# A change to a kernel

A Trainium2 kernel in raw Bass. Each change is traced through the code before it is run; then its result is given, and at the end why.

## The inputs

From the reference program:

~~~python
D_MODEL = 1024
BATCH = 1
SEQ = 256
DEPTH = 2
CHUNK = 64
N_A_LAYERS = DEPTH // 2
N_B_LAYERS = DEPTH - N_A_LAYERS
GMLP_BLOCK = 128
GMLP_WIDTH = D_MODEL
GMLP_GROUPS = 8
GMLP_GROUP_DIM = GMLP_WIDTH // GMLP_GROUPS
N_HEADS = 16
HEAD_DIM = D_MODEL // N_HEADS
LEFT_CHUNKS = 8
BAND = (LEFT_CHUNKS + 1) * CHUNK
PAD = LEFT_CHUNKS * CHUNK
REL_CLIP = 128
REL_SIZE = 2 * REL_CLIP + 1
D_FF = ((8 * D_MODEL // 3 + 127) // 128) * 128
CONV_WIDTH = 3
EPS = 1e-6
NEG_INF = -1e30
HEAD_DIM_2 = 64
N_HEADS_2 = D_MODEL // HEAD_DIM_2
FOX_HEADS = N_HEADS_2 // 2
SWA_HEADS = N_HEADS_2 - FOX_HEADS
SWA_KV_HEADS = max(1, SWA_HEADS // 4)
SWA_WINDOW = 128
Q_BLOCK = 128
DSA_HEADS = N_HEADS_2
DSA_KV_HEADS = max(1, DSA_HEADS // 4)
IDX_HEADS = 8
IDX_DIM = 64
DSA_TOPK_MAX = 256
D_FF_2 = 2816
N_EXPERTS = 8
TOP_K = 2
D_FF_EXPERT = 1408
ROPE_THETA = 10000.0
NORM_EPS = 1e-6
N_EVEN = (DEPTH + 1) // 2
N_ODD = DEPTH // 2
EVEN_IN = sum(EVEN_SPLITS)
ODD_IN = sum(ODD_SPLITS)
def setup_inputs(seed=0):
    out = dict(first_inputs(seed))
    for name, value in second_inputs(seed + 1).items():
        if name != "x":
            out[name + "_2"] = value
    return out
def setup_inputs(seed=0):
    import zlib
    import numpy as np
    out = dict(_drawn_inputs(seed))
    spreads = {}
    factors = {'a_v_norm_g': 3.639,
     'a_b_s': 3.695,
     'kv_norm_g': 4.077,
     'b_norm_g': 8.0,
     'f_conv_b': 3.828,
     'e_norm_mix_2': 3.711,
     'e_sinks_2': 6.449,
     'o_norm_mix_2': 3.004,
     'o_router_b_2': 20.397,
     'o_norm_ffn_2': 3.457}
    for name, (base, spread) in spreads.items():
        noise = np.random.default_rng([zlib.crc32(name.encode()), seed]).standard_normal(out[name].shape)
        drawn = base * np.exp(spread * noise) if base else spread * noise
        out[name] = __import__('jax').numpy.asarray(drawn.astype(out[name].dtype))
    for name, factor in factors.items():
        out[name] = (out[name] * factor).astype(out[name].dtype)
    return out
~~~

## The kernel

This version passes the check below. Parts that the changes do not touch are left out, as marked.

~~~python
from contextlib import ExitStack
import concourse.bass as bass
from concourse import mybir
F32 = mybir.dt.float32
F32R = mybir.dt.float32r
I32 = mybir.dt.int32
U32 = mybir.dt.uint32
ALU = mybir.AluOpType
ACT = mybir.ActivationFunctionType
AXX = mybir.AxisListType.X
P = 128
D = 1024
S = 256
NT = S // P
KT = D // P
DH = 64
NH = D // DH
FF = 2816
FK = FF // P
FE = 1408
NE = 8
W = 512
SLOT = 2048
RAW = 6
SPL = 3
AHEAD = 2
EXP = 18
EPS = 1e-6
NEG = -1e30
GONE = -3e38
E_IN = 2312
O_IN = 2120
E_ORDER = (3, 4, 0, 1, 2)
# ... lines 34 to 59 left out
def chunks_of(n, order=None):
    return [(c * W, min(W, n - c * W)) for c in order or range((n + W - 1) // W)]
def slots_of(kt, w):
    if kt * w <= SLOT:
        return [kt]
    return ([kt % 4] if kt % 4 else []) + [4] * (kt // 4)
ADA = 24
class Plan:
    def __init__(self):
# ... lines 69 to 81 stand in the diff
                    self.width.append(SLOT)
                    self.q.append(None)
# ... lines 84 to 108 stand in the diff
        begin("moe")
        for _ in range(NE):
            expert()
        begin("spare")
        add([SLOT] * AHEAD)
# ... lines 114 to 116 left out
        self.s_of = [s for s, q in enumerate(self.q) if q is not None]
# ... lines 118 to 120 left out
    def up(self, name, k=1):
        self.n[name] = self.n.get(name, 0) + k
        return self(name)
# ... lines 124 to 134 left out
def build_program(nc, x_in, cols_in, rows_in, vg_in, fg1_in, fg_in, pos_in, ws_in, toep_in, rw_in, stream_in, out):
    PL = Plan()
    AT, QAT = PL.at, PL.qat
    ctx = ExitStack()
    with ctx:
# ... lines 140 to 142 left out
        def sem(name):
            if name not in sems:
                sems[name] = ctx.enter_context(nc.semaphore(name))
            return sems[name]
        h = sb("h", [P, NT, D])
        tok = sb("tok", [P, 3 * NT * D])
        xhi = sb("xhi", [P, KT, S], F32R)
        xlo = sb("xlo", [P, KT, S], F32R)
        raw = sb("raw", [P, RAW, SLOT])
        whi = sb("whi", [P, SPL, SLOT], F32R)
        wlo = sb("wlo", [P, SPL, SLOT], F32R)
        gates = sb("gates", [P, 2, D])
        ident = sb("ident", [P, P])
        ones = sb("ones", [P, P])
# ... lines 157 to 162 left out
        scl2 = sb("scl", [P, 2, 2, KT])
        shf2 = sb("shf", [P, 2, 2, KT])
        gcol = sb("gcol", [P, 2, 2, KT])
        cs = sb("cs", [P, KT])
        acc = sb("acc", [P, W])
        st = sb("st", [P, 64])
# ... lines 169 to 171 left out
        ps = ctx.enter_context(nc.psum_tensor("ps", [P, 8, 512], F32))
# ... lines 173 to 184 left out
        with nc.sbuf_tensor("ahi", [P, FK, S], F32R) as ahi, nc.sbuf_tensor("alo", [P, FK, S], F32R) as alo:
            pass
        af = sb("attn_scratch", [P, FK * S])[:, :]
        lf = sb("head_scratch", [P, FK * S])[:, :]
        TA, TB, TC = (tok[:, n * NT * D:(n + 1) * NT * D].rearrange("p (t d) -> p t d", t=NT) for n in range(3))
        te = tok[:, 0:NT * E_W].rearrange("p (t d) -> p t d", t=NT)
        to = tok[:, 0:NT * O_IN].rearrange("p (t d) -> p t d", t=NT)
        xT_c = tok[:, 2 * NT * D:3 * NT * D].rearrange("p (k s) -> p k s", k=KT)
# ... lines 193 to 199 stand in the diff
        SM_C, PT_C = (sm_0, sm_1, two_of(tok[:, 0:768])), (two_of(tok[:, 1024:1792]), two_of(tok[:, 2048:2816]))
        SM_E, PT_E = (sm_0, sm_1, two_of(tok[:, 0:768])), (two_of(tok[:, 5376:6144]), two_of(tok[:, E_W:E_W + 768]))
        SM_O, PT_O = (sm_0, sm_1, two_of(tok[:, 0:768])), (two_of(tok[:, 5376:6144]), two_of(tok[:, O_IN:O_IN + 768]))
# ... lines 203 to 221 left out
        left = af[:, 2944:3456].rearrange("p (t k) -> p t k", t=NT)
# ... lines 223 to 244 left out
        EVEN = ([head(fqT[:, hh], fkT[:, hh], te[:, :, E_FV + hh * DH:E_FV + (hh + 1) * DH],
# ... lines 246 to 254 left out
        parts = lambda t: slice(t * P, t * P + (t + 1) * P)
        def turned_before(name):
            return sum(n % 2 for s, _, n in PL.ada if s < AT[name])
        def wait_lo(eng, q, i=None, per=0):
            eng.wait_ge(sem("lo_done"), PL.s_of[q] + 1 if i is None else i * per + (PL.s_of[q] + 1))
# ... lines 260 to 315 left out
            g.wait_ge(sem("h_added"), 4)
# ... lines 317 to 320 left out
        def _(pe):
# ... lines 322 to 324 left out
            def mm3(o, xh, xl, wh, wl, start, stop):
                pe.matmul(o, xh, wh, start=start, stop=False)
                pe.matmul(o, xh, wl, start=False, stop=False)
                return pe.matmul(o, xl, wh, start=False, stop=stop)
# ... lines 329 to 333 left out
                    pe.wait_ge(sem("acc_free"), T("acc", 1))
# ... lines 335 to 350 left out
                            last.then_inc(sem("t0_done"), 1)
                        if mid is not None and t == 0:
                            mid(j)
                    last.then_inc(sem("w_used"), 1)
# ... lines 355 to 359 left out
            def proj(width, early=False, mid=None, after=None):
                def second_half(j, k):
                    if k > 4 and late_x[0]:
                        pe.wait_ge(sem("x_ready"), T.up("x_ready", 2))
                        late_x[0] = False
                product(width, KT, xhi, xlo, at_slot=second_half, early=early, mid=mid, after=after)
# ... lines 366 to 375 left out
            def tail(src, wait=None):
                pe.wait_ge(sem("tr_free"), T("tr"))
                for t in range(NT):
                    if t and wait:
                        wait()
                    for k in range(4):
                        last = pe.transpose(trb(k // 2)[:, k % 2, t * P:(t + 1) * P], src[:, t, k * P:(k + 1) * P], ident[:, :])
                        if t and k % 2:
                            last.then_inc(sem("tr"), 1)
                            T.up("tr")
                for r in range(2):
                    pe.wait_ge(sem("tr_free"), T("tr", 1))
                    for t in range(NT):
                        for k in range(2):
                            kk = 4 + 2 * r + k
                            last = pe.transpose(trb(r)[:, k, t * P:(t + 1) * P], src[:, t, kk * P:(kk + 1) * P], ident[:, :])
                    last.then_inc(sem("tr"), 1)
                    T.up("tr")
            def rounds(srcs, first=0):
                for r in range(0, len(srcs), 2):
                    n = first + r // 2
                    if T.n.get("tr", 0) - (n > 0) > 0:
                        pe.wait_ge(sem("tr_free"), T("tr", 1 if n else 0))
                    for k in range(r, min(r + 2, len(srcs))):
                        for t in range(NT):
                            src = srcs[k](t)
# ... lines 402 to 407 stand in the diff
            def x_ready():
                pe.wait_ge(sem("x_ready"), T.up("x_ready", 2))
                late_x[0] = True
            def transposes(n, i=None):
                pe.wait_ge(sem("tok_ready"), T.up("tok_ready"))
                pe.wait_ge(sem("tr_free"), T("tr"))
                for f in range(n):
                    for t in range(NT):
                        last = pe.transpose(ps[:, 6 + f // 2, (f % 2) * S + t * P:(f % 2) * S + (t + 1) * P],
                                            ab[:, t, f * P:(f + 1) * P], ident[:, :])
                last.then_inc(sem("tr"), 1)
                T.up("tr")
            block_of = lambda src, k: (lambda t: src[:, t, k * P:(k + 1) * P])
            two = lambda src, r: rounds([block_of(src, 2 * r), block_of(src, 2 * r + 1)], first=r)
            def lead(slots):
                def after(j):
                    if j == slots - 2:
                        pe.wait_ge(sem("acc_free"), T("acc"))
                        two(h, 0)
                        two(h, 1)
                return after
            def rest(n):
                def mid(j):
                    if j == 0:
                        pe.wait_ge(sem("h_added"), NT * n)
# ... lines 433 to 442 stand in the diff
                down(FK, lambda: transposes(n_tr), after)
            turned = [0]
            def ada_turn(s):
                if (s, turned[0] // (ADA // 2), 2 * (turned[0] % (ADA // 2)) + 1) not in PL.ada:
                    return
                if turned[0]:
                    pe.wait_ge(sem("ada_taken"), turned[0])
                pe.wait_ge(sem("lo_done"), s + 1)
                for j in range(4):
# ... lines 452 to 463 stand in the diff
                sc = chunk_n[0] % 2
                cols_made = turned_before(name)
                if cols_made:
                    pe.wait_ge(sem("ada_taken"), cols_made)
# ... lines 468 to 529 left out
                    pe.wait_ge(sem("acc_free"), 3)
# ... lines 531 to 533 left out
            def gated(r, at):
                def mid(j):
# ... lines 536 to 553 left out
            pe.wait_ge(sem("acc_free"), T("acc", 1))
            two(TA, 0)
            two(TA, 1)
            pe.wait_ge(sem("acc_free"), T("acc"))
            two(TA, 2)
            two(TA, 3)
# ... lines 560 to 576 stand in the diff
                    pe.matmul(ps[:, 5, 8:16], tri[:, :], lgt[:, 1, :], start=False, stop=True).then_inc(sem("cum_psum"), 1)
            def window_heads(j):
                if j == 0:
# ... lines 580 to 583 left out
            def fox_heads(j):
                if j == 0:
                    pe.wait_ge(sem("fox_ready"), 1)
                    pe.wait_ge(sem("acc_free"), T("acc"))
                    rounds([te_of(E_FQ + hh * DF, DF) for hh in range(8)], first=3)
                else:
                    rounds([te_of(E_FK + hh * DF, DF) for hh in range(8)], first=7)
            proj(width[2], after=sums)
            proj(width[3], after=window_heads)
            proj(width[4], after=fox_heads)
# ... lines 594 to 614 stand in the diff
                    pe.wait_ge(sem("ix_read"), u - 3)
                r0 = ih % 2 * DH
                pe.matmul(ps[:, 2 + u % 4, 0:(t + 1) * P], iqT[r0:r0 + DH, ih // 2, t * P:(t + 1) * P],
# ... lines 618 to 624 left out
            pe.wait_ge(sem("tr_free"), T("tr"))
            pe.wait_ge(sem("acc_free"), T("acc"))
# ... lines 627 to 629 left out
            pe.wait_ge(sem("tr_free"), T("tr"))
            pe.wait_ge(sem("acc_free"), T("acc"))
# ... lines 632 to 680 left out
                    m.then_inc(sem("w_used"), 1)
# ... lines 682 to 701 left out
                    m.then_inc(sem("w_used"), 1)
# ... lines 703 to 723 left out
            pe.sem_inc(sem("w_used"), AHEAD)
# ... lines 725 to 752 left out
        def _(act):
            T = Tally()
            act.dma_start(ws, ws_in.rearrange("o g i j -> i (o g) j")).then_inc(sem("ws_landed"), 16)
            act.dma_start(gates[:, 0, :], fg1_in.to_broadcast([P, D])).then_inc(sem("fg1_landed"), 16)
# ... lines 757 to 763 left out
            def split(n, i=None, per=0):
                while pos[0] < min(n, top[0]):
                    q = pos[0]
                    pos[0] += 1
                    s = PL.s_of[q]
                    w = PL.width[s]
                    act.wait_ge(sem(f"landed{s % RAW}"), 16 * (s // RAW + 1) if i is None else i * (16 * (EXP // RAW)) + 16 * (s // RAW + 1))
                    if q >= SPL:
                        act.wait_ge(sem("w_used"), q - SPL + 1 if i is None else i * per + (q - SPL + 1))
                    act.activation(whi[:, q % SPL, 0:w], raw[:, s % RAW, 0:w], ACT.Copy).then_inc(sem("hi_done"), 1)
# ... lines 774 to 776 left out
                        act.wait_ge(sem("h_added"), T.up("h_added"))
                    act.activation(TA[:, t, :], src[:, t, :], ACT.Square, accum_out=st[:, t:t + 1]).then_inc(sem("sq"), 1)
            def roots():
                for t in range(NT):
                    act.wait_ge(sem("ms"), T.up("ms"))
                    act.activation(st[:, 4 + t:5 + t], st[:, 2 + t:3 + t], ACT.Sqrt).then_inc(sem("rms"), 1)
            def stats(src, added=True):
                act.activation(st[:, 26:27], ones[:, 0:1], ACT.Sqrt)
                squares(src, added)
                roots()
            def tail(dst, scale=None, shift=None, rounds=range(4)):
                for r in rounds:
                    act.wait_ge(sem("tr"), T.up("tr"))
                    if scale is None:
                        act.activation(dst[:, 2 * r:2 * r + 2, :], trb(r % 2), ACT.Copy).then_inc(sem("tr_free"), 1)
                        continue
                    for j in range(2):
                        k = 2 * r + j
                        kw = {} if shift is None else dict(bias=shift[:, k:k + 1])
                        m = act.activation(dst[:, k, :], trb(r % 2)[:, j, :], ACT.Identity, scale=scale[:, k:k + 1], **kw)
                    m.then_inc(sem("tr_free"), 1)
            def copies(dsts, scale=1.0, first=0):
                for r, d in enumerate(dsts, first):
                    act.wait_ge(sem("tr"), T.up("tr"))
                    src = trb(r % 2)[0:d.shape[0], 0:d.shape[1], :]
                    act.activation(d, src, ACT.Copy, scale=scale).then_inc(sem("tr_free"), 1)
            chunk_n = [0]
            def next_pair(w=W):
                chunk_n[0] += 1
                return pair((chunk_n[0] - 1) % 2, w)
            def chunk(slots=2):
                used[0] += slots
                split(used[0] + AHEAD)
                act.wait_ge(sem("w_used"), used[0])
# ... lines 811 to 816 left out
                by_tile(dst, next_pair(), func).then_inc(sem("acc_free"), 1)
            def take(dst, func=ACT.Copy, w=W, scale=1.0, heads=None):
                chunk(len(slots_of(KT, w)))
                src = next_pair(w)
                if heads:
                    src = src.rearrange("p t (h d) -> p t h d", h=heads)
                act.activation(dst, src, func, scale=scale).then_inc(sem("acc_free"), 1)
            def residual(kt=KT):
                for _ in range(2):
                    used[0] += len(slots_of(kt, W))
                    split(used[0] + AHEAD)
                    next_pair()
                T.up("acc", 2)
            def residual_then(gain, kt=KT):
# ... lines 831 to 836 left out
                tail(xT_c, gain, rounds=(0, 1))
                split(used[0] + 2)
                T.up("acc", 2)
                squares(h)
                tail(xT_c, gain, rounds=(2, 3))
# ... lines 842 to 847 stand in the diff
                cb = C_CB + layer * 2 * FK
                def evac(first=False):
                    chunk()
                    if not first:
                        act.wait_ge(sem("tr"), T("tr", -1))
                    by_tile(ab, next_pair(), ACT.Copy).then_inc(sem("tok_ready"), 1)
                def convolve(j):
                    act.wait_ge(sem("tr"), T.up("tr"))
                    act.wait_ge(sem("conv_used"), T("conv_used"))
                    for f in range(4):
                        c = (f % 2) + (f // 2) * FK + 2 * j
                        sc, bi = cols[:, cw + 4 * FK + c:cw + 4 * FK + c + 1], cols[:, cb + c:cb + c + 1]
                        m = act.activation(conv[:, f, :], ps[:, 6 + f // 2, (f % 2) * S:(f % 2 + 1) * S], ACT.Identity,
                                           scale=sc, bias=bi)
# ... lines 862 to 871 left out
            def evac_gated(m):
# ... lines 873 to 875 left out
                act.activation(sg[:, :, 0:m], next_pair(2 * m)[:, :, m:2 * m], ACT.Silu).then_inc(sem("silu"), 1)
                T.up("sg_used")
            def gated_ffn():
# ... lines 879 to 885 stand in the diff
                b, bg = T.n.get("att", 0), T.n.get("att", 0) // 2
                sc = chunk_n[0] % 2
# ... lines 888 to 897 left out
                def copy(p):
# ... lines 899 to 901 left out
                    act.activation(pT[p % 2][:, 1, :], ps[:, 7, 0:3 * P], ACT.Copy).then_inc(sem("att_c1"), 1)
                def hi(g):
                    act.wait_ge(sem("att_pv"), b + 2 * g + 2)
                    act.activation(xhi[:, 2 * g:2 * g + 2, :], ps[:, 2 * (1 - sc) + g % 2, :].rearrange("p (k s) -> p k s", k=2),
                                   ACT.Copy).then_inc(sem("att_oh"), 1)
# ... lines 907 to 926 left out
            for n in range(4):
# ... lines 928 to 937 left out
                if n == 1:
# ... lines 939 to 942 left out
                    act.wait_ge(sem("acc_free"), 2)
# ... lines 944 to 957 left out
            split(used[0] + AHEAD + 1)
            copies([kT[:, 2 * r:2 * r + 2, :] for r in range(2, 4)], first=2)
            take_scaled(TA[:, :, W:D])
            copies([qT[:, 2 * r:2 * r + 2, :] for r in range(4)], scale=DH ** -0.5)
# ... lines 962 to 980 stand in the diff
            act.activation(lgf[:, 3], lgf[:, 2], ACT.Ln).then_inc(sem("lgf_act"), 1)
            take(by_head(te[:, :, E_FQ:E_FK]), heads=8)
            split(used[0] + AHEAD + 1)
# ... lines 984 to 989 left out
            copies([skT], first=2)
            split(used[0] + AHEAD + 1)
            copies([fqT[:, 2 * r:2 * r + 2, :] for r in range(4)], scale=DH ** -0.5, first=3)
# ... lines 993 to 1007 stand in the diff
                    act.activation(ikd[:, :, 1, :], to[:, :, 2048:2112], ACT.Copy).then_inc(sem("kd_ready"), 1)
                if n == 2:
                    copies([iqT[:, 0:2, :], iqT[:, 2:4, :], ikT.unsqueeze(1)])
# ... lines 1011 to 1031 left out
            def take_gathered(between=lambda: None):
                for b in range(2):
# ... lines 1034 to 1036 left out
                    for k in range(4):
                        kk = 4 * b + k
                        m = act.activation(xg[:, kk, :], ps[:, 5 + 2 * b, k * P:(k + 1) * P], ACT.Identity,
                                           scale=scl2[:, 1, 1, kk:kk + 1], bias=shf2[:, 1, 1, kk:kk + 1])
# ... lines 1041 to 1045 left out
                act.wait_ge(sem("w_used"), i * EXP + used[0])
# ... lines 1047 to 1060 left out
                act.wait_ge(sem("w_used"), i * EXP + used[0])
# ... lines 1062 to 1106 left out
        def _(dve):
# ... lines 1108 to 1110 left out
            def link(ins):
                ins.then_inc(sem("dve"), 1)
                dve.wait_ge(sem("dve"), T.up("dve"))
            top = [QAT["end"]]
            seen = [0]
            def split(n, i=None, per=0):
                while pos[0] < min(n, top[0]):
                    q = pos[0]
                    pos[0] += 1
                    s = PL.s_of[q]
                    w = PL.width[s]
                    dve.wait_ge(sem("hi_done"), q + 1 if i is None else i * per + (q + 1))
                    dve.tensor_tensor(wlo[:, q % SPL, 0:w], raw[:, s % RAW, 0:w], whi[:, q % SPL, 0:w].bitcast(F32),
                                      ALU.subtract).then_inc(sem("lo_done"), 1)
                    if s + 1 < len(PL.kind) and PL.kind[s + 1] == "a":
                        modulate(s + 1)
# ... lines 1127 to 1151 left out
            def take_cols(n):
                while taken[0] < n:
                    ada_cols(taken[0])
                    taken[0] += 1
# ... lines 1156 to 1166 left out
                m.then_inc(sem("ada_taken"), 1)
            def chunk(wait=True, slots=2):
                used[0] += slots
                split(used[0] + AHEAD)
                if wait:
                    dve.wait_ge(sem("w_used"), used[0])
            def moments():
                for t in range(NT):
                    dve.wait_ge(sem("sq"), T.up("sq"))
                    dve.tensor_scalar(st[:, 2 + t:3 + t], st[:, t:t + 1], 1.0 / D, EPS, ALU.mult, ALU.add).then_inc(sem("ms"), 1)
            def inverses():
                for t in range(NT):
                    dve.wait_ge(sem("rms"), T.up("rms"))
                    dve.reciprocal(st[:, 6 + t:7 + t], st[:, 4 + t:5 + t]).then_inc(sem("rinv"), 1)
            def normalise(src, dst, gain=None, name="xn"):
                moments()
                for t in range(NT):
                    dve.wait_ge(sem("rms"), T.up("rms"))
                    link(dve.reciprocal(st[:, 28 + t:29 + t], st[:, 4 + t:5 + t]))
                    if gain is None:
                        m = dve.tensor_scalar(dst[:, t, :], src[:, t, :], st[:, 28 + t:29 + t], None, ALU.mult)
                    else:
                        m = dve.scalar_tensor_tensor(dst[:, t, :], src[:, t, :], st[:, 28 + t:29 + t], gain, ALU.mult, ALU.mult)
                    m.then_inc(sem(name), 1)
            def tail(src, rounds=range(4)):
                for r in rounds:
                    if used[0] and r % 2 == 0:
                        dve.wait_ge(sem("w_used"), used[0] - 1 + r // 2)
                    dve.wait_ge(sem("tr_free"), T.up("tr"))
                    x = src[:, 2 * r:2 * r + 2, :]
                    link(dve.tensor_copy(xhi[:, 2 * r:2 * r + 2, :], x))
                    dve.tensor_tensor(xlo[:, 2 * r:2 * r + 2, :], x, xhi[:, 2 * r:2 * r + 2, :].bitcast(F32), ALU.subtract)\
                        .then_inc(sem("x_ready"), 1)
            chunk_n = [0]
            def next_pair():
                chunk_n[0] += 1
                return (chunk_n[0] - 1) % 2
# ... lines 1204 to 1207 left out
            def add_h(pr_, n, t, gate=None):
                hs = h[:, t, n * W:(n + 1) * W]
                if gate is None:
                    return dve.tensor_tensor(hs, ps[:, 2 * pr_ + t, :], hs, ALU.add)
                tmp = TB[:, t, n * W:(n + 1) * W]
                link(dve.tensor_tensor(tmp, ps[:, 2 * pr_ + t, :], gates[:, gate, n * W:(n + 1) * W], ALU.mult))
                return dve.tensor_tensor(hs, tmp, hs, ALU.add)
            def residual(gate=None, kt=KT, lead=False):
                slots = len(slots_of(kt, W))
                chunk(slots=slots)
                pr_ = next_pair()
                for t in range(NT):
                    m = add_h(pr_, 0, t, gate)
                m.then_inc(sem("acc_free"), 1)
# ... lines 1222 to 1225 left out
                pr_ = next_pair()
                for t in range(NT):
                    if t == 0:
                        dve.wait_ge(sem("t0_done"), T.up("t0_done"))
                    else:
                        dve.wait_ge(sem("w_used"), used[0])
                    add_h(pr_, 1, t, gate).then_inc(sem("h_added"), 1)
# ... lines 1233 to 1238 stand in the diff
                moments()
                tail(xT_c, (2, 3))
                inverses()
            def conv_ffn(layer):
                n = FK // 2
                cw = C_CW + layer * 3 * 2 * FK
                def convolve(j):
                    dve.wait_ge(sem("conv_a"), T.up("conv_a"))
                    for tap, d in ((1, 1), (0, 2)):
                        for f in range(4):
                            c = cw + tap * 2 * FK + (f % 2) + (f // 2) * FK + 2 * j
                            o = conv[:, f, d:S]
                            src = ps[:, 6 + f // 2, (f % 2) * S:(f % 2 + 1) * S - d]
# ... lines 1252 to 1257 left out
                    dve.sem_inc(sem("tr_free"), 1)
# ... lines 1259 to 1262 left out
                    hi, lo = ahi[:, 2 * j:2 * j + 2, :], alo[:, 2 * j:2 * j + 2, :]
# ... lines 1264 to 1272 left out
                    dve.sem_inc(sem("acc_free"), 1)
# ... lines 1274 to 1280 left out
            def turn_in(j, f):
                dve.wait_ge(sem("tr"), T.up("tr"))
                src = trb(0)[:, 0:f, :]
                hi, lo = ahi[:, 2 * j:2 * j + f, :], alo[:, 2 * j:2 * j + f, :]
                link(dve.tensor_copy(hi, src))
                dve.tensor_tensor(lo, src, hi.bitcast(F32), ALU.subtract).then_inc(sem("a_ready"), 1)
                dve.wait_ge(sem("a_ready"), T.up("a_ready"))
                dve.sem_inc(sem("tr_free"), 1)
            def multiply(m, first=False):
                chunk(wait=False)
                pr_ = next_pair()
                dve.wait_ge(sem("silu"), T.up("silu"))
                if not first:
                    dve.wait_ge(sem("tr"), T("tr", -1))
                dve.tensor_tensor(ab[:, :, 0:m], pair(pr_, m), sg[:, :, 0:m], ALU.mult).then_inc(sem("tok_ready"), 1)
                dve.wait_ge(sem("tok_ready"), T.up("tok_ready"))
                dve.sem_inc(sem("acc_free"), 1)
                dve.sem_inc(sem("sg_used"), 1)
                T.up("acc")
            def gated_ffn(gate):
                n = FK // 2
                multiply(256, first=True)
                for j in range(n - 1):
                    multiply(256)
# ... lines 1305 to 1316 stand in the diff
                sc = chunk_n[0] % 2
                take_cols(turned_before(name))
                def mask(p):
# ... lines 1320 to 1322 left out
                    for u in (2 * p, 2 * p + 1):
                        first = st[:, 8 + u:9 + u] if units is EVEN and u >= 8 else -GONE
# ... lines 1325 to 1343 left out
                def lo(g):
# ... lines 1345 to 1415 left out
            dve.wait_ge(sem("acc_free"), 3)
# ... lines 1417 to 1420 left out
            dve.wait_ge(sem("acc_free"), 4)
# ... lines 1422 to 1435 left out
            T.up("acc", 2)
            T.up("tr", 8)
            dve.wait_ge(sem("bias_ready"), 1)
# ... lines 1439 to 1450 stand in the diff
            fb = rows[:, R_FB:R_FB + 8].unsqueeze(1).to_broadcast([P, NT, 8])
            link(dve.tensor_tensor(lgf[:, 0], te[:, :, E_FG:E_SQ], fb, ALU.add))
            link(dve.tensor_scalar(lgf[:, 1], lgf[:, 0], -1.0, None, ALU.mult))
            dve.tensor_tensor(lgf[:, 2], lgf[:, 0], lgf[:, 1], ALU.max).then_inc(sem("lgf"), 1)
            dve.wait_ge(sem("lgf_act"), 1)
            dve.tensor_scalar(lgf[:, 2], lgf[:, 1], 1.0, None, ALU.add).then_inc(sem("lgf"), 1)
            dve.wait_ge(sem("lgf_act"), 2)
            link(dve.tensor_scalar(lgf[:, 0], lgf[:, 0], 0.0, None, ALU.min))
            dve.tensor_tensor(lgf[:, 4], lgf[:, 0], lgf[:, 3], ALU.subtract).then_inc(sem("logf"), 1)
# ... lines 1460 to 1463 left out
            dve.sem_inc(sem("rope_done"), 1)
# ... lines 1465 to 1469 left out
            dve.tensor_scalar(of_head(E_FQ, DH), cum, DH ** 0.5, None, ALU.mult)
            dve.tensor_scalar(of_head(E_FK, DH + 1), cum, -1.0, None, ALU.mult).then_inc(sem("fox_ready"), 1)
            skip(2)
# ... lines 1473 to 1485 stand in the diff
            dve.wait_ge(sem("acc_free"), T("acc"))
            for t in range(NT):
                rope(to[:, t, 1536:2112].rearrange("p (h d) -> p h d", h=9), 9, t, rt_o)
            dve.sem_inc(sem("rope_done"), 1)
            dve.tensor_scalar(st[:, 48:64].rearrange("p (t h) -> p t h", t=NT), to[:, :, 2112:2120],
                              8 ** -0.5 * DH ** -0.5, None, ALU.mult)
            def rotate(first, heads):
                dve.wait_ge(sem("acc_free"), T.up("acc"))
# ... lines 1494 to 1518 left out
            for n in range(TOPK // 8):
                src = score if n == 0 else left
# ... lines 1521 to 1681 left out
                dve.tensor_tensor(h[:, t, :], macc[:, t, :], h[:, t, :], ALU.add).then_inc(sem("h_added"), 1)
# ... lines 1683 to 1694 left out
    def proj(w, order=None):
        kt = w.shape[0] // P
        blocks = w.reshape(kt, P, -1)
        for c, n in chunks_of(w.shape[1], order):
            k0 = 0
            for m in slots_of(kt, n):
                put(blocks[k0:k0 + m, :, c:c + n])
                k0 += m
    def side_by_side(up, gate, width=256):
# ... lines 1704 to 1728 left out
    for s, layer, n in pl.ada:
# ... lines 1730 to 1761 left out
~~~

## The check

Each version is built for the chip and then run in the instruction-level simulator with its race detector on. The run must end, and the outputs must be finite and agree with the reference within bounds. A version can fail by a data race, a semaphore race, a deadlock, NaN or inf, wrong values, a read of memory that it has not written, or a refusal by the build. The simulator fills memory that was never written with NaN and refuses most reads of bytes that still belong to an earlier tile. The race detector takes semaphore waits and drains, with what follows from them, as order. Queue order serves between TensorE's matmuls and transposes, except in the row-tile case below; on another engine it does not order a compute instruction's write after an earlier compute instruction's read, whatever the distance. It also counts as data races, when nothing orders them, two engines on one PSUM bank and 32-partition quadrant, reads included; two matmuls from different row tiles of one tiling mode into one bank and quadrant; and two Pool instructions in which different Q7 cores both read or both write the same 16 partitions, the cores being counted from each operand's start partition. A wait on an engine's compute instruction covers its earlier compute instructions. Most reads of SBUF or PSUM bytes last written under another tensor's name are refused, padding included.

## Change 1, to the kernel above

~~~diff
--- before.py
+++ after.py
@@ -69,13 +69,13 @@
         self.width, self.kind, self.q, self.at, self.qat, self.ada = [], [], [], {}, {}, []
         self.nq = 0
         left = [ADA, ADA]
-        def add(widths, layer=None, first=0):
+        def add(widths, layer=None, behind=()):
             for i, w in enumerate(widths):
                 self.kind.append("w")
                 self.width.append(w)
                 self.q.append(self.nq)
                 self.nq += 1
-                if layer is not None and i >= first and i % 2 and left[layer]:
+                if i in behind:
                     n = ADA - left[layer]
                     left[layer] -= 1
                     self.kind.append("a")
@@ -84,25 +84,29 @@
                     self.ada.append((len(self.kind) - 1, layer, n))
         def begin(name):
             self.at[name], self.qat[name] = len(self.kind), self.nq
-        def proj(name, n, order=None, kt=KT, layer=None, first=0):
+        def proj(name, n, order=None, kt=KT, layer=None, behind=(), first=None):
             begin(name)
-            add([k * w for _, w in chunks_of(n, order) for k in slots_of(kt, w)], layer, first)
+            parts = [slots_of(kt, w) for _, w in chunks_of(n, order)]
+            if first:
+                parts[0] = first
+            add([k * w for (_, w), ks in zip(chunks_of(n, order), parts) for k in ks], layer, behind)
         def expert():
             add([SLOT] * 10 + [SLOT // 2] * 2 + [SLOT] * 5 + [SLOT // 2])
         proj("gmlp_in", 2 * D, G_ORDER)
-        proj("gmlp_out", D, layer=0)
-        proj("up0", 2 * FF, layer=0, first=18)
-        proj("down0", D, kt=FK, layer=0)
-        proj("kv", 2 * D, layer=0)
-        proj("q", D, layer=0)
-        proj("attn_out", D, layer=0)
+        odd = range(1, 22, 2)
+        proj("gmlp_out", D, layer=0, behind=odd)
+        proj("up0", 2 * FF, layer=0, behind=(19, 21))
+        proj("down0", D, kt=FK, layer=0, behind=odd)
+        proj("kv", 2 * D, layer=0, behind=odd)
+        proj("q", D, layer=0, behind=odd)
+        proj("attn_out", D, layer=0, behind=odd)
         proj("up1", 2 * FF)
-        proj("down1", D, kt=FK, layer=0)
+        proj("down1", D, kt=FK, layer=0, behind=odd)
         assert not left[0]
-        proj("e_in", E_IN, E_ORDER, layer=1)
-        proj("e_out", D, layer=1)
-        proj("e_up", 2 * FF, layer=1)
-        proj("e_down", D, kt=FK, layer=1)
+        proj("e_in", E_IN, E_ORDER, layer=1, behind=odd[1:])
+        proj("e_out", D, layer=1, behind=odd)
+        proj("e_up", 2 * FF, layer=1, behind=odd[1:])
+        proj("e_down", D, kt=FK, layer=1, behind=(1, 2, 4, 5, 7, 8, 10, 11))
         assert not left[1]
         proj("o_in", O_IN, O_ORDER)
         proj("o_out", D)
@@ -193,7 +197,6 @@
         ab = tok[:, 2048:3072].rearrange("p (t c) -> p t c", t=NT)
         conv = tok[:, 3072:4096].rearrange("p (f s) -> p f s", f=4)
         sg = tok[:, 4096:4608].rearrange("p (f s) -> p f s", f=2)
-        gwide = TB.rearrange("p t (m i) -> p (t m) i", i=P)
         bias = af[:, 0:NH * S].rearrange("p (h k) -> p h k", h=NH)
         two_of = lambda x: x.rearrange("p (e k) -> p e k", e=2)
         sm_0, sm_1 = two_of(af[:, 4096:4864]), two_of(af[:, 4864:5632])
@@ -402,6 +405,48 @@
                             last = pe.transpose(trb(n % 2)[0:src.shape[1], k - r, t * P:(t + 1) * P], src, ident[:, :])
                     last.then_inc(sem("tr"), 1)
                     T.up("tr")
+            def normed_product(src, after=None):
+                pr_ = chunk_n[0] % 2
+                chunk_n[0] += 1
+                def four(t, hf):
+                    if t == hf == 0:
+                        pe.wait_ge(sem("tr_free"), T("tr"))
+                    pe.wait_ge(sem("xn"), T.up("xn"))
+                    if t and hf:
+                        pe.wait_ge(sem("tr_free"), T("tr"))
+                    for k in range(4):
+                        m = pe.transpose(ps[:, 6 + hf, k * P:(k + 1) * P], src[:, t, (4 * hf + k) * P:(4 * hf + k + 1) * P], ident[:, :])
+                    if hf:
+                        m.then_inc(sem("tr"), 1)
+                        T.up("tr")
+                    else:
+                        m.then_inc(sem("tr_first"), 1)
+                for hf in range(2):
+                    four(0, hf)
+                pe.wait_ge(sem("acc_free"), T("acc", 1))
+                q0 = pos[0]
+                pos[0] += 2
+                for t in range(NT):
+                    for j in range(2):
+                        q = q0 + j
+                        if t == 0:
+                            wait_lo(pe, q)
+                        pe.wait_ge(sem("x_ready"), T.up("x_ready"))
+                        wh = whi[:, q % SPL, :].rearrange("p (k n) -> p k n", k=4)
+                        wl = wlo[:, q % SPL, :].rearrange("p (k n) -> p k n", k=4)
+                        for k in range(4):
+                            if t == 0 and (j, k) == (1, 2):
+                                for hf in range(2):
+                                    four(1, hf)
+                            kk = 4 * j + k
+                            last = mm3(ps[:, 2 * pr_ + t, :], xhi[:, kk, t * P:(t + 1) * P], xlo[:, kk, t * P:(t + 1) * P],
+                                       wh[:, k, :], wl[:, k, :], kk == 0, kk == KT - 1)
+                        if t:
+                            last.then_inc(sem("w_used"), 1)
+                            ada_turn(PL.s_of[q] + 1)
+                            if after is not None:
+                                after(j)
+                T.up("acc")
             def norm_tail(src):
                 pe.wait_ge(sem("xn"), T.up("xn"))
                 tail(src, lambda: pe.wait_ge(sem("xn"), T.up("xn")))
@@ -433,10 +478,15 @@
                         two(h, 2)
                         two(h, 3)
                 return mid
-            def gated_ffn(n_tr, mid=None, after=None):
+            def gated_ffn(n_tr, mid=None, after=None, normed=False):
                 n = FK // 2
-                x_ready()
-                for j in range(n):
+                if normed:
+                    normed_product(TA, gate_blocks(0, 1, 0))
+                    proj(W, after=gate_blocks(0, 1, 1))
+                    transposes(n_tr)
+                else:
+                    x_ready()
+                for j in range(2 if normed else 0, n):
                     proj(W, mid=None if j else mid)
                     if j:
                         transposes(n_tr)
@@ -452,12 +502,18 @@
                     m = pe.matmul(ps[:, 4, j:j + 1], acc[:, j * P:(j + 1) * P], ones[:, 0:1], start=True, stop=True)
                 m.then_inc(sem("ada_cols"), 1)
                 turned[0] += 1
-            def broadcast_gates():
-                pe.wait_ge(sem("gwide"), T.up("gwide"))
-                pe.wait_ge(sem("acc_free"), T("acc"))
-                for m_ in range(2 * KT):
-                    m = pe.matmul(ps[:, m_ // 4, m_ % 4 * P:(m_ % 4 + 1) * P], gwide[:, m_, :], ident[:, :], start=True, stop=True)
-                m.then_inc(sem("gates_psum"), 1)
+            def gate_blocks(layer, g, hf):
+                def after(j):
+                    if j == 1 or (layer == 1 and (g, hf) == (0, 1)):
+                        pe.wait_ge(sem("ada_taken"), (layer + 1) * (ADA // 2))
+                        n = T.up("gates") - 1
+                        if n:
+                            pe.wait_ge(sem("gates_ready"), n)
+                        for k in range(4):
+                            c = 4 * hf + k
+                            m = pe.transpose(ps[:, 5, k * P:(k + 1) * P], gcol[:, layer, g, c:c + 1].to_broadcast([P, P]), ident[:, :])
+                        m.then_inc(sem("gates_psum"), 1)
+                return after
             def attention(units, name, sm, pT, after=None):
                 n = len(units) // 2
                 b, bg = T.n.get("att", 0), T.n.get("att", 0) // 2
@@ -560,17 +616,14 @@
             pe.wait_ge(sem("tr_free"), T("tr"))
             attention(CHUNKED, "attn_out", SM_C, PT_C, lead(2))
             gated_ffn(4, rest(3))
-            norm_tail(TA)
-            broadcast_gates()
-            x_ready()
-            pe.wait_ge(sem("gates_ready"), 1)
             width = [w for _, w in chunks_of(E_IN, E_ORDER)]
             te_of = lambda c, w=P: (lambda t: te[:, t, c:c + w])
-            proj(width[0])
-            proj(width[1])
+            normed_product(TA, gate_blocks(0, 0, 0))
+            proj(width[1], after=gate_blocks(0, 0, 1))
             def sums(j):
                 if j == 0:
                     pe.wait_ge(sem("logf"), 1)
+                    pe.wait_ge(sem("gates_ready"), 2)
                     lgt = lgf[:, 4]
                     pe.matmul(ps[:, 5, 0:8], tri[:, :], lgt[:, 0, :], start=True, stop=True)
                     pe.matmul(ps[:, 5, 8:16], ones[:, :], lgt[:, 0, :], start=True, stop=False)
@@ -594,21 +647,18 @@
             pe.wait_ge(sem("acc_free"), T("acc"))
             pe.wait_ge(sem("tr_free"), T("tr"))
             attention(EVEN, "e_out", SM_E, PT_E)
-            norm_tail(TA)
-            gated_ffn(2)
-            norm_tail(TA)
-            broadcast_gates()
-            x_ready()
-            pe.wait_ge(sem("gates_ready"), 2)
+            gated_ffn(2, normed=True)
             width = [w for _, w in chunks_of(O_IN, O_ORDER)]
-            for n in range(3):
-                proj(width[n])
+            normed_product(TA, gate_blocks(1, 0, 0))
+            proj(width[1], after=gate_blocks(1, 0, 1))
+            proj(width[2], after=gate_blocks(1, 1, 0))
             tile_of = lambda c: (lambda t: to[:, t, c:c + P])
             pe.wait_ge(sem("kd_ready"), 2)
             rounds([tile_of(1536 + n * P) for n in range(4)] + [lambda t: ikd[:, t].rearrange("p c d -> p (c d)")])
-            proj(width[3])
+            proj(width[3], after=gate_blocks(1, 1, 1))
             pe.wait_ge(sem("tr_free"), T("tr"))
             pe.wait_ge(sem("acc_free"), T("acc"))
+            pe.wait_ge(sem("gates_ready"), 8)
             for u in range(16):
                 t, ih = u // 8, u % 8
                 if u >= 4:
@@ -842,6 +892,39 @@
                 act.activation(st[:, 26:27], ones[:, 0:1], ACT.Sqrt)
                 roots()
                 act.wait_ge(sem("rinv"), T.up("rinv", NT))
+            def residual_normed(kt, layer, part, gained=False):
+                slots = len(slots_of(kt, W))
+                used[0] += slots
+                split(used[0] + AHEAD)
+                next_pair()
+                used[0] += slots
+                split(used[0] + 2)
+                next_pair()
+                act.activation(st[:, 26:27], ones[:, 0:1], ACT.Sqrt)
+                def square(t, hf):
+                    c = slice(hf * W, (hf + 1) * W)
+                    act.activation(TA[:, t, c], h[:, t, c], ACT.Square, accum_out=st[:, 8 * hf + t:8 * hf + t + 1]).then_inc(sem("sq"), 1)
+                    if gained:
+                        act.wait_ge(sem("hg"), T.up("hg"))
+                        junk = gates[:, 1, 0:W] if t and hf else TC[:, t, c]
+                        act.activation(junk, TB[:, t, c], ACT.Square, accum_out=st[:, 10 + 2 * hf + t:11 + 2 * hf + t])\
+                            .then_inc(sem("sq"), 1)
+                act.wait_ge(sem("h_half"), T.up("h_half"))
+                for t in range(NT):
+                    square(t, 0)
+                for t in range(NT):
+                    act.wait_ge(sem("h_added"), T.up("h_added"))
+                    square(t, 1)
+                    act.wait_ge(sem("ms"), T.up("ms"))
+                    if gained:
+                        act.activation(st[:, 36 + 2 * t:38 + 2 * t], st[:, 32 + 2 * t:34 + 2 * t], ACT.Sqrt).then_inc(sem("rms"), 1)
+                    else:
+                        act.activation(st[:, 4 + t:5 + t], st[:, 2 + t:3 + t], ACT.Sqrt).then_inc(sem("rms"), 1)
+                    act.wait_ge(sem("tr"), T.up("tr"))
+                    for k in range(4, KT):
+                        m = act.activation(xT_c[:, k, t * P:(t + 1) * P], ps[:, 7, (k - 4) * P:(k - 3) * P], ACT.Identity,
+                                           scale=scl2[:, layer, part, k:k + 1], bias=shf2[:, layer, part, k:k + 1])
+                    m.then_inc(sem("tr_free"), 1)
             def conv_ffn(layer):
                 n = FK // 2
                 cw = C_CW + layer * 3 * 2 * FK
@@ -879,7 +962,8 @@
                 n = FK // 2
                 for j in range(n):
                     evac_gated(256)
-                residual(FK)
+                    if j < 2:
+                        take_gate(1, j)
                 T.up("tr", n)
             def attention(units, pT):
                 n = len(units) // 2
@@ -962,19 +1046,17 @@
             attention(CHUNKED, PT_C)
             residual_then(cols[:, C_GF1:C_GF1 + KT])
             conv_ffn(1)
-            residual(FK)
-            stats(h)
-            def take_gates():
+            def take_gate(g, hf):
                 act.wait_ge(sem("gates_psum"), T.up("gates_psum"))
-                act.activation(gates[:, :, :].rearrange("p m (n c) -> p (m n) c", c=W), ps[:, 0:4, :], ACT.Copy)\
-                    .then_inc(sem("gates_ready"), 1)
+                act.activation(gates[:, g, hf * W:(hf + 1) * W], ps[:, 5, :], ACT.Copy).then_inc(sem("gates_ready"), 1)
+            residual_normed(FK, 0, 0, gained=True)
+            split(used[0] + 3)
             act.wait_ge(sem("h_normed"), NT)
-            stats(h, False)
-            tail(xT_c, scl2[:, 0, 0, :], shf2[:, 0, 0, :])
-            take_gates()
             by_head = lambda x: x.rearrange("p t (h d) -> p t h d", h=8)[:, :, :, 0:DH]
             take(te[:, :, E_FG:E_FG + W])
+            take_gate(0, 0)
             take(te[:, :, E_FG + W:E_W], w=E_W - E_FG - W)
+            take_gate(0, 1)
             act.wait_ge(sem("lgf"), 1)
             act.activation(lgf[:, 1], lgf[:, 2], ACT.Exp, scale=-1.0).then_inc(sem("lgf_act"), 1)
             act.wait_ge(sem("lgf"), 2)
@@ -993,15 +1075,13 @@
             take(te[:, :, E_FV:E_FG])
             copies([fkT[:, 2 * r:2 * r + 2, :] for r in range(4)], first=7)
             attention(EVEN, PT_E)
-            residual()
-            stats(h)
-            tail(xT_c, scl2[:, 0, 1, :], shf2[:, 0, 1, :])
+            residual_normed(KT, 0, 1)
             gated_ffn()
-            stats(h)
-            tail(xT_c, scl2[:, 1, 0, :], shf2[:, 1, 0, :])
-            take_gates()
+            residual_normed(FK, 1, 0)
             for n, (c, w) in enumerate(chunks_of(O_IN, O_ORDER)):
                 take(to[:, :, c:c + w], w=w)
+                if n < 4:
+                    take_gate(n // 2, n % 2)
                 if n == 1:
                     act.wait_ge(sem("rope_done"), 2)
                     act.activation(ikd[:, :, 0, :], to[:, :, 2048:2112], ACT.Copy)
@@ -1233,6 +1313,91 @@
                 T.up("acc", 2)
                 dve.wait_ge(sem("h_added"), T.up("h_added", NT))
                 dve.sem_inc(sem("acc_free"), 1)
+            def residual_normed(kt, gate, layer, part, gained=False):
+                slots = len(slots_of(kt, W))
+                def gain(t, n):
+                    c = slice(n * W, (n + 1) * W)
+                    dve.tensor_tensor(TB[:, t, c], h[:, t, c], gates[:, 0, c], ALU.mult).then_inc(sem("hg"), 1)
+                def add(pr_, t):
+                    m = add_h(pr_, 1, t, gate)
+                    m.then_inc(sem("h_added"), 1)
+                    T.up("h_added")
+                    if gained:
+                        dve.wait_ge(sem("h_added"), T("h_added"))
+                        gain(t, 1)
+                def factor(t):
+                    dve.wait_ge(sem("sq"), T.up("sq", 2 if gained else 1))
+                    if gained:
+                        m1, m2 = st[:, 32 + 2 * t:33 + 2 * t], st[:, 33 + 2 * t:34 + 2 * t]
+                        link(dve.tensor_scalar(m1, st[:, 8 + t:9 + t], 1.0 / D, st[:, 2 + t:3 + t], ALU.mult, ALU.add))
+                        link(dve.tensor_scalar(m2, m1, EPS, st[:, 14 + t:15 + t], ALU.mult, ALU.add))
+                        dve.scalar_tensor_tensor(m2, st[:, 12 + t:13 + t], 1.0 / D, m2, ALU.mult, ALU.add).then_inc(sem("ms"), 1)
+                    else:
+                        dve.tensor_scalar(st[:, 2 + t:3 + t], st[:, 8 + t:9 + t], 1.0 / D, st[:, 28 + t:29 + t], ALU.mult, ALU.add)\
+                            .then_inc(sem("ms"), 1)
+                def normed(t):
+                    dve.wait_ge(sem("rms"), T.up("rms"))
+                    if gained:
+                        link(dve.reciprocal(st[:, 40 + 2 * t:42 + 2 * t], st[:, 36 + 2 * t:38 + 2 * t]))
+                        r = st[:, 41 + 2 * t:42 + 2 * t]
+                    else:
+                        r = st[:, 6 + t:7 + t]
+                        link(dve.reciprocal(r, st[:, 4 + t:5 + t]))
+                    for n in range(2):
+                        c = slice(n * W, (n + 1) * W)
+                        dve.tensor_scalar(TA[:, t, c], (TB if gained else h)[:, t, c], r, None, ALU.mult).then_inc(sem("xn"), 1)
+                def halves(t, hf):
+                    x = xT_c[:, 4 * hf:4 * hf + 4, t * P:(t + 1) * P]
+                    hi, lo = (y[:, 4 * hf:4 * hf + 4, t * P:(t + 1) * P] for y in (xhi, xlo))
+                    link(dve.tensor_copy(hi, x))
+                    dve.tensor_tensor(lo, x, hi.bitcast(F32), ALU.subtract).then_inc(sem("x_ready"), 1)
+                def first_blocks(t):
+                    dve.wait_ge(sem("tr_first"), T.up("tr_first"))
+                    for k in range(4):
+                        m = dve.tensor_scalar(xT_c[:, k, t * P:(t + 1) * P], ps[:, 6, k * P:(k + 1) * P], scl2[:, layer, part, k:k + 1],
+                                              shf2[:, layer, part, k:k + 1], ALU.mult, ALU.add)
+                    link(m)
+                    halves(t, 0)
+                def last_blocks(t):
+                    dve.wait_ge(sem("tr_free"), T.up("tr"))
+                    halves(t, 1)
+                chunk(slots=slots)
+                pr_ = next_pair()
+                if gained:
+                    dve.wait_ge(sem("fg1_landed"), 16)
+                for t in range(NT):
+                    m = add_h(pr_, 0, t, gate)
+                m.then_inc(sem("h_half"), 1)
+                dve.wait_ge(sem("h_half"), T.up("h_half"))
+                dve.sem_inc(sem("acc_free"), 1)
+                if gained:
+                    for t in range(NT):
+                        gain(t, 0)
+                used[0] += slots
+                split(used[0] + 2)
+                pr_ = next_pair()
+                dve.wait_ge(sem("sq"), T.up("sq", 4 if gained else 2))
+                for t in range(NT):
+                    e = st[:, 2 + t:3 + t] if gained else st[:, 28 + t:29 + t]
+                    m = dve.tensor_scalar(e, st[:, t:t + 1], 1.0 / D, EPS, ALU.mult, ALU.add)
+                    if gained:
+                        m = dve.tensor_scalar(st[:, 14 + t:15 + t], st[:, 10 + t:11 + t], 1.0 / D, None, ALU.mult)
+                link(m)
+                dve.wait_ge(sem("t0_done"), T.up("t0_done"))
+                add(pr_, 0)
+                factor(0)
+                normed(0)
+                first_blocks(0)
+                dve.wait_ge(sem("w_used"), used[0])
+                add(pr_, 1)
+                T.up("acc", 2)
+                dve.wait_ge(sem("h_added"), T("h_added"))
+                dve.sem_inc(sem("acc_free"), 1)
+                last_blocks(0)
+                factor(1)
+                normed(1)
+                first_blocks(1)
+                last_blocks(1)
             def residual_then(kt=KT):
                 residual(kt=kt, lead=True)
                 split(used[0] + 2)
@@ -1305,12 +1470,6 @@
                     turn_in(j, 2)
                 split(used[0] + SPL)
                 turn_in(n - 1, 2)
-                residual(gate, kt=FK)
-            def widen_gates(layer):
-                take_cols((layer + 1) * (ADA // 2))
-                dve.wait_ge(sem("ada_taken"), (layer + 1) * (ADA // 2))
-                g = gcol[:, layer, :, :].rearrange("p m k -> p (m k)").unsqueeze(2).to_broadcast([P, 2 * KT, P])
-                dve.tensor_copy(gwide, g).then_inc(sem("gwide"), 1)
             def attention(units, name, sm, pT):
                 n = len(units) // 2
                 b, bg = T.n.get("att", 0), T.n.get("att", 0) // 2
@@ -1439,12 +1598,11 @@
             attention(CHUNKED, "attn_out", SM_C, PT_C)
             residual_then()
             conv_ffn(1)
-            residual(kt=FK)
-            dve.wait_ge(sem("fg1_landed"), 16)
-            normalise(h, h, gates[:, 0, :], "h_normed")
-            normalise(h, TA)
-            widen_gates(0)
-            tail(xT_c)
+            residual_normed(FK, None, 0, 0, gained=True)
+            for t in range(NT):
+                dve.tensor_scalar(h[:, t, :], TB[:, t, :], st[:, 40 + 2 * t:41 + 2 * t], None, ALU.mult).then_inc(sem("h_normed"), 1)
+            split(used[0] + 3)
+            take_cols(ADA // 2)
             skip(2)
             T.up("acc", 2)
             dve.wait_ge(sem("acc_free"), T("acc"))
@@ -1473,13 +1631,11 @@
             T.up("acc", 3)
             T.up("tr", 11)
             attention(EVEN, "e_out", SM_E, PT_E)
-            residual(0)
-            normalise(h, TA)
-            tail(xT_c)
+            residual_normed(KT, 0, 0, 1)
             gated_ffn(1)
-            normalise(h, TA)
-            widen_gates(1)
-            tail(xT_c)
+            residual_normed(FK, 1, 1, 0)
+            split(used[0] + 3)
+            take_cols(ADA)
             skip(1)
             skip(1, slots=1)
             T.up("acc", 2)
~~~

### Trace

1. The diff in order.
- Plan: `behind` replaces `first` and parity. It moves the "a" slots in e_in, e_up and e_down, and so the raw ring, `acc` and bank 4.
- `gwide` is removed.
- PE gains `normed_product` (banks 6 and 7, `tr_first`, `tr`, `xn`, `x_ready`) and a `normed` branch in `gated_ffn`. `gate_blocks` (bank 5, `gates_psum`, `gates_ready`) replaces `broadcast_gates`.
- PE call sites change, with `gates_ready` waits at 2 and 8.
- ACT gains `residual_normed` and `take_gate(g, hf)`.
- DVE gains `residual_normed`. `widen_gates` goes, and `split(used[0] + 3)` with `take_cols` stands in its place.

2. Do the "a" counts still add up? Layer 0: gmlp_out has 4 slots, giving 2. up0 has 22 slots and `(19, 21)`, giving 2. down0 has 2·[2,4,4,4,4,4] = 12 slots, giving 6. kv gives 4, q 2, attn_out 2, down1 6: 24. Layer 1: e_in has 10 slots (264·8 = 2112 > 2048, so two for the narrow chunk), `odd[1:]` gives 4; e_out 2; e_up 10; e_down 8: 24. Both asserts hold and the total is unchanged, so later stream positions and the EXP alignment stay.

3. Can the new spacing lock up? e_down starts at n=16 on i=1, with turns on i=2, 5, 8, 11. The even entry on i=10 needs at most the turn on i=8, which needs lo of i≤8 only. The old gap from a turn to the next even entry was also two slots. The body of `modulate` is left out; no printed line makes a cycle. Index 1 of e_in and of e_up now carries none, which suits `normed_product`, since it holds both slots.

4. Do both first slots fit? q0 and q0+1 must be resident through t=0. `split(used[0] + 2)` on both engines reaches q0+1; for q0+1 ACT waits `w_used` ≥ q0-1, which PE reaches in the residual without ACT's squares. `split(used[0] + 3)` then needs `w_used` ≥ q0, the residual's end. No cycle.

5. PE/DVE/ACT handshake. t=0: DVE `add(pr_, 0)`, ACT sq and rms, `normed(0)` gives xn twice. PE finishes the residual, then `four(0,0)` gives `tr_first` and `four(0,1)` gives `tr`. DVE `first_blocks(0)` gives x_ready 1, `add(pr_, 1)` follows, and `last_blocks(0)` gives 2 after ACT's `tr_free`. PE at (j,k)=(1,2) wants xn 3 and 4; DVE makes them from `w_used`, sq and rms, with nothing further from PE. Then x_ready 3 and 4. `tr` rises by 2 on PE, ACT's and DVE's tallies rise by 2, and `tr_free` rises by 2. The counts agree.

6. Is bank 6 overwritten while DVE reads it? `four(1,0)` has no tr_free wait, but PE has already passed the `x_ready` of `halves(0,0)`, issued after `link(m)`. Bank 7 for t=1 waits `tr_free`. Closed.

7. xhi overwritten while e_out reads it? The old `tail` waited on w_used. Now `halves(0,0)` follows `tr_first`, incremented by a transpose behind every e_out matmul. The Trainium skill's tensor engine page states that MATMULs complete in program order. Closed.

8. Junk writes. TC and xT_c are both tok 4096:6144. Junk covers offsets 0:512 and 1024:1536 before the first tile, then 512:1024; DVE's first xT_c write (k<4, 0:1024) waits for both sq of (0,1). The fourth junk would land on 1536:2048, where tile 0 of xT_c already lies; it goes to `gates[:, 1, 0:W]`, which nobody needs until `take_gate(1, 0)`. TB is not a temporary in the gained case, as gate is None. ACT's read of TB is closed by sq, and te's overwrite by `h_normed`.

9. Arithmetic. m1 = Σh²/D + eps; m2 = eps·m1 + Σ(hg)²/D. TB/√m1 is the first norm and TB/√m2 the second of the first, exactly including eps. Columns: squares 0,1,8,9 and 10–13; partials 2,3,14,15; then 32–35, 36–39, 40–43. `st[:, 41+2t]` is 1/√m2, `st[:, 40+2t]` is 1/√m1. The sinks at 16–23 are untouched. sq counts 4 then 2 and 2 gained, 2 then 1 and 1 otherwise, as waited. Increments of `hg` match ACT's order (0,0),(1,0),(0,1),(1,1).

10. Does the odd condition in `gate_blocks` fire twice? Layer 1 (0,1) goes with `width[1]` of o_in; DVE's `skip(1, slots=1)` shows a single slot, so only j=0 occurs. Eight blocks, eight `take_gate`. The transpose of a broadcast `gcol` column gives out[i,j] = gcol[j], as the old matmul did. A step-0 operand is one ordinary element step, and the fp32 output fills 4·128 = 512 columns, one bank.

11. Bank 5 users. Each block waits `gates_ready` n-1. `sums` waits 2, the index heads (banks 2–5) wait 8. PE waits `ada_taken` 12 or 24, and DVE's `take_cols` comes before any wait on the new product's end. For `to`, DVE's `split(used[0] + 3)` can pass while PE runs on, because ACT's `take` splits q0+2 first.

12. Does DVE read gates before ACT writes them? e_out follows PE's wait for 2. For the FFN gate, `take_gate(1, 1)` precedes the silu of j=2, which DVE awaits. fg1 in `gates[:, 0]` has been read before `normed(0)`, well ahead of the first block.

13. `acc_free`: PE waits T-1 for the pair that the residual's first half freed after `h_half`. DVE's second increment precedes `halves(0,1)`, hence ACT's next increment; order kept. ACT's new helper drops `T.up("acc", 2)`, but `take` never tallies acc on ACT, and the printed ACT waits on it are constants. h_added still rises by 2.

14. No printed line yields a fault. The riskiest access is `four(1,0)` into bank 6, closed by `x_ready` after `link(m)`; next is the fourth junk write, closed by its move to gates. What remains is in the left-out `modulate` and cols code under the new spacing. The forecast is a pass.

Verdict before the run: it passes the check (chance of passing: 80 in 100).

### Result

The version passed the check. It also gave the right result on a Trainium2 chip.

## Why change 1 passed

A near version failed with a data race:

~~~text
RaceCondition: Single-core race (core 0)
WRITE(tok) without proper synchronization with prior op READ(tok) which is DVE instruction #686, but this WRITE is only synchronized with DVE instructions through #685.
Prior Instruction I-10216 : DVE TensorCopy wait:S[tr_free]>=55 out=[dt.float32r@xhi_set+1024:[[2048, 128], [256, 4], [1, 128]]] in=[dt.float32@tok_set+5120:[[6144, 128], [256, 4], [1, 128]]]  update:S[dve]++1
Current Instruction I-7889 : ACT Activation wait:S[hg]>=4 out=[dt.float32@tok_set+5632:[[6144, 128], [1, 512]], dt.float32@st_set+13:[[64, 128], [1, 1]]] in=[dt.float32@tok_set+3584:[[6144, 128], [1, 512]], 0, 1, 0] func=ActivationFunctionType.Square  update:S[sq]++1
~~~

From that version to this one:

~~~diff
--- before.py
+++ after.py
@@ -901,5 +901,4 @@
                 split(used[0] + 2)
                 next_pair()
-                T.up("acc", 2)
                 act.activation(st[:, 26:27], ones[:, 0:1], ACT.Sqrt)
                 def square(t, hf):
@@ -908,7 +907,8 @@
                     if gained:
                         act.wait_ge(sem("hg"), T.up("hg"))
-                        act.activation(TC[:, t, c], TB[:, t, c], ACT.Square, accum_out=st[:, 10 + 2 * hf + t:11 + 2 * hf + t])\
+                        junk = gates[:, 1, 0:W] if t and hf else TC[:, t, c]
+                        act.activation(junk, TB[:, t, c], ACT.Square, accum_out=st[:, 10 + 2 * hf + t:11 + 2 * hf + t])\
                             .then_inc(sem("sq"), 1)
-                act.wait_ge(sem("acc_free"), T("acc", 1))
+                act.wait_ge(sem("h_half"), T.up("h_half"))
                 for t in range(NT):
                     square(t, 0)
@@ -1368,11 +1368,10 @@
                 for t in range(NT):
                     m = add_h(pr_, 0, t, gate)
+                m.then_inc(sem("h_half"), 1)
+                dve.wait_ge(sem("h_half"), T.up("h_half"))
+                dve.sem_inc(sem("acc_free"), 1)
                 if gained:
-                    link(m)
                     for t in range(NT):
                         gain(t, 0)
-                    dve.sem_inc(sem("acc_free"), 1)
-                else:
-                    m.then_inc(sem("acc_free"), 1)
                 used[0] += slots
                 split(used[0] + 2)
~~~

The fragile place is the scratch output of the second Square in ACT's `residual_normed`. `TC` and `xT_c` are the same bytes, tok 4096 to 6143. For t=1, hf=1, `TC[:, t, c]` starts at 4096 + 1024 + 512 = 5632, and `xT_c` blocks k=6 and 7 lie there. By then ACT has written tile 0 of those blocks, and DVE's `last_blocks(0)` has still to copy them.

The near version's message names that pair. The read is the TensorCopy of `halves(0, 1)`, from tok+5120 in four blocks 256 apart, the last two at 5632 and 5888. The write is the Square to tok+5632 with sum in st+13, waiting `S[hg]>=4`. The fourth `hg` comes from `gain(1, 1)` inside `add(pr_, 1)`, which DVE issues before `last_blocks(0)`, so the wait covers #685 and not #686.

The passing version writes that output to `gates[:, 1, 0:W]`. Those bytes are free until `take_gate(1, 0)`, later on ACT. The other three outputs stay in TC safely: DVE's first `xT_c` write follows `factor(0)`, which waits on `sq` for them, and ACT's own `xT_c` writes (k=4 to 7) follow its wait on `ms`, which `factor(0)` raises after that wait.

The deciding rule is the checker's: a wait on an engine's compute instruction does not cover that engine's later ones. The other differing lines, on `h_half` and `acc_free`, are not in the message.

The trace in hindsight. The forecast was right. Step 8 decided it: it found the overlap of the fourth output with tile 0 of `xT_c` and the line that moves it, as the near run confirms. Step 12 is false in "fg1 has been read before `normed(0)`": `gain(1, 1)` reads `gates[:, 0, c]` in `add(pr_, 1)`, after `normed(0)` and `first_blocks(0)`. It is still safe, since ACT waits for the fourth `hg` before it reaches `take_gate(0, 0)`. Step 3 rested on the left-out `modulate`, and step 10 took the narrow `width[1]` of o_in from `skip(1, slots=1)`, the order being left out. The pass settles both doubts for this run.

To carry over. When a fused norm begins filling a transposed buffer per tile while later squares still dump scratch into the same bytes, check each scratch write by offset against the other engine's pending reads, and whether the semaphore it waits on was raised before or after them.
